# A change to a kernel

A Trainium2 kernel in Tile for eight cores. Each change is traced through the code before it is run; then its result is given, and at the end why.

## The inputs

From the reference program:

~~~python
D_MODEL = 1024
BATCH = 1
SEQ = 512
DEPTH = 1
CHUNK = 64
HEAD_DIM = 64
N_FOX_HEADS = D_MODEL // (2 * HEAD_DIM)
N_SB_HEADS = D_MODEL // (2 * HEAD_DIM)
N_HEADS = N_FOX_HEADS + N_SB_HEADS
D_FOX = N_FOX_HEADS * HEAD_DIM
D_SB = N_SB_HEADS * HEAD_DIM
D_MIX = D_FOX + D_SB
QBLOCK = 128
N_EXPERTS = 16
N_GROUPS = 4
EXPERTS_PER_GROUP = N_EXPERTS // N_GROUPS
TOP_K = 2
D_EXPERT = D_MODEL
EXPERT_BLOCK = 128
DEEPNORM_ALPHA = (2 * DEPTH) ** 0.25
DEEPNORM_BETA = (8 * DEPTH) ** -0.25
LN_EPS = 1e-5
RMS_EPS = 1e-6
N_MOD = 6
SPLIT_POINTS = (D_FOX, 2 * D_FOX, 3 * D_FOX, 4 * D_FOX, 4 * D_FOX + N_FOX_HEADS,
                4 * D_FOX + N_FOX_HEADS + D_SB, 4 * D_FOX + N_FOX_HEADS + 2 * D_SB)
N_IN = 4 * D_FOX + N_FOX_HEADS + 3 * D_SB
kernel_name = "hybrid_fox_stickbreak_grouped_moe_deepnorm"
_drawn_inputs = setup_float32
def setup_float32(seed: int = 0) -> dict:
    key = jax.random.key(0)
    ks = jax.random.split(key, 18)
    f32 = jnp.float32
    nrm = lambda k, shape, s: jax.random.normal(k, shape, f32) * s
    col_scale = jnp.concatenate([jnp.ones((2 * D_FOX,), f32), jnp.full((D_FOX,), DEEPNORM_BETA, f32),
                                 jnp.ones((D_FOX + N_FOX_HEADS + 2 * D_SB,), f32),
                                 jnp.full((D_SB,), DEEPNORM_BETA, f32)])
    return {
        "x": nrm(ks[0], (BATCH, SEQ, D_MODEL), 1.0),
        "c": nrm(ks[1], (BATCH, D_MODEL), 1.0),
        "w_mod": nrm(ks[2], (DEPTH, D_MODEL, N_MOD * D_MODEL), 0.5 * D_MODEL ** -0.5),
        "b_mod": nrm(ks[3], (DEPTH, N_MOD * D_MODEL), 0.02),
        "w_in": nrm(ks[4], (DEPTH, D_MODEL, N_IN), D_MODEL ** -0.5) * col_scale,
        "b_forget": jax.random.uniform(ks[5], (DEPTH, N_FOX_HEADS), f32, 1.0, 5.0),
        "out_norm_g": 1.0 + nrm(ks[6], (DEPTH, D_MIX), 0.02),
        "w_out": nrm(ks[7], (DEPTH, D_MIX, D_MODEL), D_MIX ** -0.5 * DEEPNORM_BETA),
        "ln1_g": 1.0 + nrm(ks[8], (DEPTH, D_MODEL), 0.02),
        "ln1_b": nrm(ks[9], (DEPTH, D_MODEL), 0.02),
        "w_router": nrm(ks[10], (D_MODEL, N_EXPERTS), D_MODEL ** -0.5),
        "b_router": nrm(ks[11], (N_EXPERTS,), 0.01),
        "w_gate": nrm(ks[12], (DEPTH, N_EXPERTS, D_MODEL, D_EXPERT), D_MODEL ** -0.5),
        "w_up": nrm(ks[13], (DEPTH, N_EXPERTS, D_MODEL, D_EXPERT), D_MODEL ** -0.5 * DEEPNORM_BETA),
        "w_down": nrm(ks[14], (DEPTH, N_EXPERTS, D_EXPERT, D_MODEL), D_EXPERT ** -0.5 * DEEPNORM_BETA),
        "ln2_g": 1.0 + nrm(ks[15], (DEPTH, D_MODEL), 0.02),
        "ln2_b": nrm(ks[16], (DEPTH, D_MODEL), 0.02),
    }
def setup_float32(seed=0):
    import zlib
    import numpy as np
    out = dict(_drawn_inputs(seed))
    spreads = {}
    factors = {'out_norm_g': 4.424, 'ln2_g': 2.874, 'ln2_b': 2.858}
    for name, (base, spread) in spreads.items():
        noise = np.random.default_rng([zlib.crc32(name.encode()), seed]).standard_normal(out[name].shape)
        drawn = base * np.exp(spread * noise) if base else spread * noise
        out[name] = __import__('jax').numpy.asarray(drawn.astype(out[name].dtype))
    for name, factor in factors.items():
        out[name] = (out[name] * factor).astype(out[name].dtype)
    return out
def setup_inputs():
    return {k: jnp.asarray(v).astype(jnp.bfloat16) for k, v in setup_float32(0).items()}
~~~

## The kernel

This version passes the check below. Parts that the changes do not touch are left out, as marked.

~~~python
from concourse import mybir
import concourse.bass as bass
from concourse.kernels.custom_comms import mesh
from concourse.dve_ops import TENSOR_MUL_SAT
bf = mybir.dt.bfloat16
f32 = mybir.dt.float32
f16 = mybir.dt.float16
ACT = mybir.ActivationFunctionType
ALU = mybir.AluOpType
AX = mybir.AxisListType
G8 = [list(range(8))]
ALPHA = 2.0 ** 0.25
NEG = -1.0e30
BIG = 3.0e38
i32 = mybir.dt.int32
u32 = mybir.dt.uint32
SYNC = mybir.DependencyInfo(mybir.DependencyClass.Sync, mybir.DependencyReason.DATA)
def input_shard_spec():
    c8 = ("core_a", "core_b", "hbm")
    return {
        "w_gate": (None, None, None, c8),
        "w_up": (None, None, None, c8),
        "w_down": (None, None, c8, None),
    }
def kernel(tc, ins, outs):
    nc = tc.nc
    ds = bass.ds
    pid = nc.partition_id()
    I = {k: ins[k] for k in ins}
    with tc.sbuf_pool(name="sb", bufs=1) as sb:
        early = tc.sbuf_pool(name="early", bufs=1)
        eb = early.__enter__()
        EARLY = {"cT", "wm1", "wm2", "bm1", "bm2", "xs", "wqk", "wv", "bfg", "uT", "qT", "kT", "vv", "gt", "lf", "m1", "m1all", "m2", "m2all", "perm", "pmask",
# ... lines 34 to 37 left out
        def T(shape, dt, name):
            return (eb0 if name in EARLY0 else eb if name in EARLY else sb).tile(shape, dt, name=name)
# ... lines 40 to 70 left out
        def ld(c, out, in_, eng=q):
            late.append(eng.dma_start(out=out, in_=in_))
            cost.append(c)
# ... lines 74 to 112 left out
        gates = [[], [], [], [], []]
        for n in range(len(late)):
# ... lines 115 to 123 left out
            else:
                tc.add_manual_dep(late[n].ins, late[m].ins.name, SYNC, reason="pace")
        first = gates[0]
        def open_gate(lst, ins):
            for d in lst:
                tc.add_manual_dep(d.ins, ins.ins.name, SYNC, reason="pace")
        gp = nc.gpsimd
# ... lines 131 to 143 left out
        def warm(ps_tile, n, after=None):
            for _ in range(n):
                mm = nc.tensor.matmul(ps_tile[:], wz[:, 0:128], wz[:], start=True, stop=True, skip_group_check=True)
                if after is not None:
                    tc.add_manual_dep(mm.ins, after.ins.name, SYNC, reason="keep the PE clock up")
                    after = None
        gp.affine_select(idb[:], onesb[:], pattern=[[1, 128]], compare_op=ALU.is_equal, fill=0.0, base=0, channel_multiplier=-1)
        nc.vector.tensor_copy(idh[:], idb[:])
        gp.affine_select(mfox[:], zb[:], pattern=[[-1, 128]], compare_op=ALU.is_ge, fill=NEG, base=0, channel_multiplier=1)
        gp.affine_select(msb[:], zb[:], pattern=[[1, 128]], compare_op=ALU.is_gt, fill=NEG, base=0, channel_multiplier=-1)
        gp.affine_select(ntri[:], nones[:], pattern=[[-1, 128]], compare_op=ALU.is_ge, fill=0.0, base=0, channel_multiplier=1)
        sc1 = T([128, 8], f32, "sc1")
        cs = T([128, 8], f16, "cs")
# ... lines 157 to 171 left out
        FB = T([128, 512], f32, "FB")
# ... lines 173 to 178 left out
        rs8 = T([128, 8, 1], f32, "rs8")
        tt8 = T([128, 8], f32, "tt8")
        ss8 = T([128, 8], f32, "ss8")
        sq8 = T([128, 8, 64], f32, "sq8")
        nc.vector.memset(smf[:], 1.0)
        gall = sb.tile([128, 4, 32], f32, name="gall")
        x1all = sb.tile([128, 4, 1024], f16, name="x1all")
        xh = sb.tile([128, 4, 512], bf, name="xh")
        cctx = tc.collective(replica_groups=G8, shared_outs=[m1all[:], m2all[:], a2r[:], x1all[:], gall[:], xh[:]], sems=6)
        cc = cctx.__enter__()
        bcast = cc.remote_dma_broadcast_einops
        with tc.psum_pool(name="ps0", bufs=1) as ps, tc.manual_schedule(engines={mybir.EngineType.PE, mybir.EngineType.Activation}):
            def bank(nm, shape, dt=f32, bufs=1):
                return ps.tile(shape, dt, name=nm, bufs=bufs)
            def xpose(k, px, js):
                for j in js:
                    nc.tensor.transpose(px[:, j * 128:(j + 1) * 128], xs[:, j, k * 128:(k + 1) * 128], idb[:])
            pxs = []
            warm(bank("pl", [128, 512], f32, 2), 5)
            for k in range(5):
                nm = ("z0", "z1", "z2", "pv", "pv")[k]
                pxs.append(bank(nm, [128, 512], bf, 2 if nm == "pv" else 1))
                xpose(k, pxs[k], (0, 1))
            warm(bank("pl", [128, 512], f32, 2), 1)
            p1 = bank("of", [128, 2])
            for j in range(2):
# ... lines 205 to 207 left out
            ev = nc.vector.tensor_copy(m1[:], p1[:])
            open_gate(first[1:], ev)
            inc = bcast(m1all[:], m1[:], remote_sem=cc.sems[0], repeat="R p f -> S p R f")
            cc.wait_inc(cc.sems[0], inc, acquire=[m1all[:]])
            sca = T([128, 8], f32, "sca")
            nc.vector.tensor_scalar(sca[:], m1all[:, 4:8, :].rearrange("p r j -> p (r j)"), 1.0, None, ALU.add)
            warm(bank("pl", [128, 512], f32, 2), 3)
            for k in range(5):
                xpose(k, pxs[k], (2, 3))
# ... lines 217 to 245 left out
            for j in range(4):
                L = 512 - j * 128
# ... lines 248 to 253 left out
            def vproj(j):
                pv = bank("pv", [128, 2, 192], f32, 2)
                for i in range(2):
                    for k in range(8):
                        nc.tensor.matmul(pv[:, i, :], uT[:, k, (2 * j + i) * 128:(2 * j + i + 1) * 128], wv[:, k, 0:192], start=(k == 0), stop=(k == 7), skip_group_check=True)
                nc.vector.tensor_copy(vv[:, 2 * j:2 * j + 2, :], pv[:])
            actx = tc.sbuf_pool(name="at", bufs=2)
            at = actx.__enter__()
            def fox_qk(i):
                L = (i + 1) * 128
                pl = bank("pl", [128, 512], f32, 2)
                nc.tensor.matmul(pl[:, i * 128:L], idb[:], mfox[:], start=True, stop=False, skip_group_check=True)
                nc.tensor.matmul(pl[:, 0:L], qT[0:64, i * 128:L], kT[0:64, 0:L], start=False, stop=True, skip_group_check=True)
                nm = at.tile([128, 1], f32, name="nm", bufs=4)
                lg = at.tile([128, 512], f32, name="lg")
                nc.vector.tensor_tensor_reduce(out=lg[:, 0:L], in0=pl[:, 0:L], in1=FB[:, 0:L], scale=-1.0, scalar=BIG, op0=ALU.add, op1=ALU.min, accum_out=nm[:])
                P = at.tile([128, L], f16, name=f"P{i}", bufs=1)
                sl = i
                nc.scalar.activation(P[:, 0:L], lg[:, 0:L], ACT.Exp, bias=nm[:], scale=-1.0, accum_out=smf[:, sl:sl + 1])
                return P
            def fox_t(i, P):
                L = (i + 1) * 128
                pt = bank("pv", [128, 512], f16, 2)
                for j in range(i + 1):
                    nc.tensor.transpose(pt[:, j * 128:(j + 1) * 128], P[:, j * 128:(j + 1) * 128], idh[:])
                PT = at.tile([128, 512], f16, name="PT")
                nc.vector.tensor_copy(PT[:, 0:L], pt[:, 0:L])
                return PT
            def fox_m(i, PT):
                for j in range(i + 1):
                    nc.tensor.matmul(of[:, i, :], PT[:, j * 128:(j + 1) * 128], vv[:, j, 0:64], start=(j == 0), stop=(j == i), skip_group_check=True)
            def sb_acc(j):
                L = 512 - j * 128
                z = pz[j]
                for j2 in range(j, 4):
                    nc.tensor.matmul(z[:, (j2 - j) * 128:L], ntri[:] if j2 == j else nones[:], spT[:, j2, j2 * 128:], start=False, stop=True, skip_group_check=True)
                nc.scalar.activation(wT[:, j, j * 128:], z, ACT.Exp)
# ... lines 291 to 324 left out
            incm = bcast(m2all[:], m2[:], remote_sem=cc.sems[1], repeat="R p f -> S p R f")
            warm(wpl, 6)
            pot = bank("pv", [128, 512], f16, 2)
            a2f = a2a[:].rearrange("p a b -> p (a b)")
            nc.vector.scalar_tensor_tensor(tt8[:], smf[:], 64e-6, smf[:], ALU.mult, ALU.mult)
            nc.scalar.activation(sq8[:, 4:8, :], os_[:], ACT.Square)
            nc.vector.tensor_reduce(ss8[:, 4:8], sq8[:, 4:8, :], AX.X, ALU.add)
            nc.scalar.activation(sq8[:, 0:4, :], of[:], ACT.Square)
            nc.vector.tensor_reduce(ss8[:, 0:4], sq8[:, 0:4, :], AX.X, ALU.add)
            tadd = nc.vector.tensor_tensor(tt8[:], tt8[:], ss8[:], ALU.add)
            nc.scalar.activation(tt8[:], tt8[:], ACT.Ln, scale=1.0 / 64)
            nc.scalar.activation(rs8[:, :, 0], tt8[:], ACT.Exp, scale=-0.5)
            with tc.issue_after(tadd.ins):
                nc.vector.tensor_tensor(gt[:], of[:], gt[:], ALU.mult)
            nc.vector.tensor_tensor(Oa[:, :, 0:64], gt[:], rs8[:, 0:4, :].to_broadcast([128, 4, 64]), ALU.mult)
            for i in range(4):
                nc.scalar.activation(Oa[:, i, 64:128], os_[:, i, :], ACT.Copy, scale=rs8[:, 4 + i, :])
            for i in range(4):
                nc.tensor.transpose(pot[:, i * 128:(i + 1) * 128], Oa[:, i, :], idh[:])
            warm(wpl, 4)
            open_gate(gates[1], nc.vector.tensor_scalar(a2f, pot[:], ongf[:], None, ALU.mult))
            actx.__exit__(None, None, None)
        early0.__exit__(None, None, None)
        inca = bcast(a2r[:], a2a[:], remote_sem=cc.sems[2], rearrange="R p S f -> S p R f")
        cc.wait_inc(cc.sems[1], incm, acquire=[m2all[:]])
        cc.wait_inc(cc.sems[2], inca, acquire=[a2r[:]])
        lb = sb
        gown = eb.tile([64, 32], f32, name="gown")
        nc.vector.memset(gown[:, 21:32], 0.0)
        eps = eb.tile([128, 1], f32, name="eps")
        eps2 = lb.tile([128, 1], f32, name="eps2")
        nc.vector.memset(eps[:], 1e-5)
        nc.vector.memset(eps2[:], 1e-5 / ALPHA ** 2)
        stri = lb.tile([128, 128], f16, name="stri")
        ones1 = lb.tile([128, 128], f16, name="ones1")
        iot = lb.tile([128, 512], f16, name="iot")
        toki = lb.tile([128, 4], i32, name="toki")
        tokr = lb.tile([128, 4], i32, name="tokr")
        tok = lb.tile([128, 4], f16, name="tok")
        esel = lb.tile([4, 4, 128], f16, name="esel")
        ones4 = lb.tile([4, 4, 128], f16, name="ones4")
        bmf = eb.tile([128, 128], f32, name="bmf")
        idf = eb.tile([128, 128], f32, name="idf")
        onek = lb.tile([128, 128], f16, name="onek")
        zer = lb.tile([128, 16], f32, name="zer")
# ... lines 370 to 372 left out
        nc.vector.memset(zer[:], 0.0)
        gp.affine_select(stri[:], ones1[:], pattern=[[-1, 128]], compare_op=ALU.is_ge, fill=0.0, base=0, channel_multiplier=1)
        nc.vector.tensor_scalar(stri[:], stri[:], -1.0, None, ALU.mult)
        gp.iota(iot[:], pattern=[[1, 512]], base=0, channel_multiplier=0, allow_small_or_imprecise_dtypes=True)
        gp.iota(toki[:], pattern=[[16, 4]], base=0, channel_multiplier=1)
        gp.iota(tokr[:], pattern=[[0, 4]], base=0, channel_multiplier=1)
        nc.vector.tensor_scalar(tokr[:], tokr[:], 4, None, ALU.logical_shift_right)
        nc.vector.tensor_scalar(tokr[:], tokr[:], 48, None, ALU.mult)
        nc.vector.tensor_tensor(tok[:], toki[:], tokr[:], ALU.add)
        gp.affine_select(esel[:], ones4[:], pattern=[[1, 4], [0, 128]], compare_op=ALU.is_equal, fill=0.0, base=0, channel_multiplier=-1)
        nc.vector.tensor_copy(idf[:], idb[:])
        nc.vector.tensor_tensor(bmf[:, 0:64], idf[:, 0:64], idf[:, 64:128], ALU.add)
        nc.vector.tensor_scalar(bmf[:, 0:64], bmf[:, 0:64], 1.0 / 1024, None, ALU.mult)
        nc.vector.tensor_copy(bmf[:, 64:128], bmf[:, 0:64])
        xow = lb.tile([128, 4, 64], f16, name="xow")
        osc = lb.tile([64, 2], f32, name="osc")
        eown = eb.tile([128, 1, 16], f32, name="eown")
        nc.vector.tensor_copy(eown[:, 0, :], idf[:, ds(pid * 16, 16)])
        onef = eb.tile([128, 1], f32, name="onef")
        nc.vector.memset(onef[:], 1.0)
        gfc = lb.tile([128, 8], f32, name="gfc")
        shp = lb.tile([128, 8], f32, name="shp")
        scp = lb.tile([128, 8], f32, name="scp")
        one1 = eb.tile([128, 1], f32, name="one1")
        nc.vector.memset(one1[:], 1.0)
        onep = eb.tile([128, 128], f16, name="onep")
        nc.vector.memset(onep[:], 1.0)
        perm = T([128, 8, 128], f16, "perm")
        for k in range(8):
            gp.affine_select(perm[:, k, :].rearrange("p (a b) -> p a b", b=16), onep[:].rearrange("p (a b) -> p a b", b=16), pattern=[[0, 8], [-8, 16]], compare_op=ALU.is_equal, fill=0.0, base=-k, channel_multiplier=1)
        pmask = T([128, 1, 8], f16, "pmask")
        gp.affine_select(pmask[:, 0, :], onep[:, 0:8], pattern=[[-16, 8]], compare_op=ALU.is_ge, fill=0.0, base=0, channel_multiplier=1)
        gp.affine_select(pmask[:, 0, :], pmask[:, 0, :], pattern=[[16, 8]], compare_op=ALU.is_ge, fill=0.0, base=15, channel_multiplier=-1)
        with tc.psum_pool(name="ps3", bufs=1) as ps, tc.sbuf_pool(name="lt", bufs=1) as lt, tc.manual_schedule(engines={mybir.EngineType.PE}):
            x1 = lt.tile([128, 512], f16, name="x1")
            u2own = lt.tile([128, 8, 64], f16, name="u2own")
            gab = lt.tile([128, 512], f32, name="gab")
            mrs = m2all[:].rearrange("p r j -> p (r j)")
            msp = lt.tile([128, 2, 32], f16, name="msp")
            nc.vector.tensor_copy(msp[:, 0, :], mrs)
            nc.vector.tensor_tensor(msp[:, 1, :], mrs, msp[:, 0, :], ALU.subtract)
            pga = ps.tile([128, 512], f32, name="pga")
            for k in range(8):
                h, j = k // 4, k % 4
                for t in range(2):
                    nc.tensor.matmul(pga[h * 64:h * 64 + 64, j * 128:(j + 1) * 128], msp[:, t, k:k + 1].to_broadcast([128, 64]), idh[:], start=(j == 0 and t == 0), stop=(j == 3 and t == 1), skip_group_check=True)
            nc.scalar.activation(gab[:], pga[:], ACT.Identity, bias=one1[:])
            r1 = lt.tile([128, 512], f32, name="r1")
            py = ps.tile([128, 512], f32, name="py")
# ... lines 422 to 425 left out
            ppm = ps.tile([128, 8, 16], f32, name="ppm")
# ... lines 427 to 429 left out
            pms = lt.tile([128, 2, 8, 8], f32, name="pms")
# ... lines 431 to 435 left out
            bsp = lt.tile([128, 8], f32, name="bsp")
# ... lines 437 to 439 left out
            shf = lt.tile([128, 8], f32, name="shf")
            l1f = lb.tile([128, 2, 8, 1], f32, name="l1f")
# ... lines 442 to 448 left out
            wrs = lt.tile([128, 8, 2, 16], f16, name="wrs")
            wrf = lt.tile([128, 8, 16], f32, name="wrf")
            wrb = lt.tile([128, 8, 16], f32, name="wrb")
# ... lines 452 to 456 left out
            lgt = ps.tile([64, 16], f32, name="plg")
            for k in range(8):
                nc.tensor.matmul(lgt[:], shf[:, k:k + 1].to_broadcast([128, 64]), wrb[:, k, :], start=(k == 0), stop=False)
            pm = lt.tile([64, 5], f32, name="pm")
            nc.vector.memset(pm[:, 0:1], 0.0)
            mxt = lt.tile([64, 8], f32, name="mxt")
            nc.vector.memset(mxt[:], 1.0e38)
            mv = lt.tile([128, 2], f32, name="mv")
            mv2 = lt.tile([128, 2], f32, name="mv2")
            rstd = lt.tile([128, 1], f32, name="rstd")
            nmr = lt.tile([128, 1], f32, name="nmr")
            sqj = lt.tile([128, 512], f32, name="sqj")
# ... lines 469 to 471 left out
            pmv = ps.tile([128, 2], f32, name="pmv")
# ... lines 473 to 477 left out
            nc.scalar.activation(rstd[:], rstd[:], ACT.Exp, scale=-0.5)
            open_gate(gates[2], nc.vector.tensor_scalar(x1[:], r1[:], mv2[:, 0:1], rstd[:], ALU.subtract, ALU.mult))
            inc = 0
            for h in range(2):
                for j in range(4):
                    inc += bcast(x1all[:, j, h * 512:(h + 1) * 512], x1[h * 64 + 16 * j:h * 64 + 16 * j + 16, :], remote_sem=cc.sems[3], repeat="R p f -> S (R p) f")
            pxt = ps.tile([128, 2, 4, 64], f16, name="pxt")
            pxv = pxt[:].rearrange("p h k t -> p k h t")
# ... lines 486 to 488 left out
            for k in range(8):
                for t in range(2):
                    nc.tensor.matmul(lgt[:], u2own[:, k, :], wrs[:, k, t, :], start=False, stop=(k == 7 and t == 1))
            sow = lt.tile([128, 2, 4, 16], f32, name="sow")
            for t, v in enumerate((scp, shp)):
                nc.vector.tensor_tensor(sow[:, t], v[:].rearrange("p (k o) -> p k o", o=1)[:, 4:8].to_broadcast([128, 4, 16]), eown[:].to_broadcast([128, 4, 16]), ALU.mult)
            pso = ps.tile([64, 2], f32, name="pso")
            for t in range(2):
                nc.tensor.matmul(pso[:, t:t + 1], sow[:, t].rearrange("p k a -> p (k a)"), onef[:], start=True, stop=True, skip_group_check=True)
            nc.vector.tensor_copy(osc[:], pso[:])
            warm(py, 11)
            nmx = lt.tile([64, 1], f32, name="nmx")
            pr = lt.tile([64, 16], f32, name="pr")
            sm = lt.tile([64, 1], f32, name="sm")
# ... lines 503 to 505 left out
            sel = lt.tile([64, 4, 4], f32, name="sel")
            sl = sel[:].rearrange("p a b -> p (a b)")
            nc.vector.scalar_tensor_tensor(sl, pr[:], sm[:], br[:], ALU.mult, ALU.add)
            pp = lt.tile([64, 4, 6], f32, name="pp")
# ... lines 510 to 512 left out
            gs = lt.tile([64, 4], f32, name="gs")
            nc.vector.tensor_reduce(gs[:], pp[:], AX.X, ALU.max)
            gm = lt.tile([64, 1], f32, name="gm")
            nc.vector.tensor_reduce(gm[:], gs[:], AX.X, ALU.max)
            eq = lt.tile([64, 4], f32, name="eq")
            nc.vector.tensor_scalar(eq[:], gs[:], gm[:], -NEG, ALU.is_equal, ALU.mult)
            nc.vector.tensor_tensor_scan(pm[:, 1:5], eq[:], eq[:], 0.0, ALU.max, ALU.max)
            Mb = lt.tile([64, 4, 1], f32, name="Mb")
            nc.vector.tensor_tensor(Mb[:, :, 0], pm[:, 1:5], pm[:, 0:4], ALU.subtract)
            selm = lt.tile([64, 4, 4], f32, name="selm")
            nc.vector.scalar_tensor_tensor(selm[:], Mb[:].to_broadcast([64, 4, 4]), NEG, sel[:], ALU.add, ALU.add)
            nc.vector.tensor_scalar(gown[:, 16:20], Mb[:, :, 0], 0.0, None, ALU.is_gt)
            mx = lt.tile([64, 8], f32, name="mx")
# ... lines 526 to 528 left out
            rp = lt.tile([64, 16], f32, name="rp")
            nc.vector.match_replace(rp[:], mxt[:], sf, 3.0e30)
            gdone = nc.vector.scalar_tensor_tensor(gown[:, 0:16], rp[:], 3.0e30, pr[:], ALU.is_equal, ALU.mult, accum_out=gown[:, 20:21])
            open_gate(gates[3], gdone)
            inc2 = 0
            for j in range(4):
                inc2 += bcast(gall[:, j, :], gown[16 * j:16 * j + 16, :], remote_sem=cc.sems[4], repeat="R p f -> S (R p) f")
            cc.wait_inc(cc.sems[3], inc, acquire=[x1all[:]])
            cc.wait_inc(cc.sems[4], inc2, acquire=[gall[:]])
            nc.vector.tensor_copy(xow[:].rearrange("p j (k a) -> p j k a", a=16), x1all[:, :, ds(pid * 128, 128)].rearrange("p j (a k) -> p j k a", k=8)[:, :, 4:8, :])
        early.__exit__(None, None, None)
        with tc.psum_pool(name="ps4", bufs=1) as ps, tc.sbuf_pool(name="mo", bufs=1) as mo, tc.manual_schedule(engines={mybir.EngineType.PE}):
            PG = [ps.tile([128, 512], f32, name=f"pg{i}") for i in range(2)]
            PU = [ps.tile([128, 512], f32, name=f"pu{i}") for i in range(2)]
            PY = [ps.tile([128, 512], f32, name=f"py{i}") for i in range(2)]
            xsT = mo.tile([128, 8, 1024], bf, name="xsT")
            GB = mo.tile([128, 4, 1024], bf, name="GB")
            CW = (5, 3)
            ych = [mo.tile([128, 1024, CW[h]], bf, name=f"y{h}") for h in range(2)]
            Mh = mo.tile([128, 4, 4], f16, name="Mh")
            evg = nc.vector.tensor_copy(Mh[:], gall[:, :, 16:20].rearrange("p j g -> p g j"))
            pc = ps.tile([128, 2, 16], f32, name="mi")
            nc.tensor.matmul(pc[:, 0, :], ones1[:], Mh[:].rearrange("p g j -> p (g j)"), start=True, stop=True, skip_group_check=True)
            nc.tensor.matmul(pc[:, 1, :], stri[:], Mh[:].rearrange("p g j -> p (g j)"), start=False, stop=True, skip_group_check=True)
            warm(PY[0], 5)
            incl = mo.tile([128, 16], f32, name="incl")
            nc.vector.tensor_tensor_scan(incl[:], pc[:, 0, :], zer[:], 0.0, ALU.add, ALU.add)
            ctl = mo.tile([1, 8], i32, name="ctl")
            pt_ = mo.tile([128, 4, 4], f32, name="pt_")
            nc.vector.tensor_tensor(pt_[:].rearrange("p g j -> p (g j)"), pc[:, 1, :], incl[:], ALU.add)
            nc.vector.tensor_tensor(pt_[:], pt_[:], Mh[:], ALU.mult)
            pos = mo.tile([128, 4], f32, name="pos")
            nc.vector.tensor_reduce(pos[:], pt_[:].rearrange("p g j -> p j g"), AX.X, ALU.add)
            P = mo.tile([128, 4, 512], f16, name="P")
# ... lines 563 to 566 left out
            cn = mo.tile([1, 4], f32, name="cn")
            nc.vector.tensor_copy(cn[:], ev)
            nc.vector.tensor_tensor(cn[:, 1:4], ev[:, 1:4], ev[:, 0:3], ALU.subtract)
            nc.vector.tensor_scalar(cn[:], cn[:], 1.0, None, ALU.max)
            nc.vector.tensor_copy(ctl[:, 0:4], cn[:])
            pxo = [PU[1][0:64, 0:256], PG[1][0:64, 0:256]]
            for j in range(4):
                for h in range(2):
                    nc.tensor.matmul(pxo[h], xow[:, j, :], P[:, j, h * 256:h * 256 + 256], start=(j == 0), stop=(j == 3))
            xos = mo.tile([64, 512], bf, name="xos")
            xoa = nc.scalar.activation(xos[:, 256:512], pxo[1], ACT.Identity, bias=osc[:, 1:2], scale=osc[:, 0:1])
            xoe = nc.vector.tensor_scalar(xos[:, 0:256], pxo[0], osc[:, 0:1], osc[:, 1:2], ALU.mult, ALU.add)
            tc.declare_no_dep(xoe.ins, xoa.ins, reason="other columns of the same tile")
            incx = 0
            for k in range(4):
                incx += bcast(xh[:, k, :], xos[16 * k:16 * k + 16, :], remote_sem=cc.sems[5], repeat="R p f -> S (R p) f")
            cc.wait_inc(cc.sems[5], incx, acquire=[xh[:]])
            with tc.issue_after(xoe.ins):
                gp.memset(xsT[:, :, 512:1024], 0.0)
                gp.memset(GB[:, :, 512:1024], 0.0)
            g4 = mo.tile([128, 4, 4], f16, name="g4")
            g4f = mo.tile([128, 4, 4], f32, name="g4f")
            nc.vector.tensor_reduce(g4f[:], gall[:, :, 0:16].rearrange("p j (g e) -> p j e g", e=4), AX.X, ALU.add)
            rg = mo.tile([128, 4, 1], f32, name="rg")
            nc.vector.reciprocal(rg[:], gall[:, :, 20:21])
            nc.vector.tensor_tensor(g4[:], g4f[:], rg[:].to_broadcast([128, 4, 4]), ALU.mult)
            pgs = ps.tile([4, 512], f32, name="mi")
            for j in range(4):
                nc.tensor.matmul(pgs[:], g4[:, j, :], P[:, j, :], start=(j == 0), stop=(j == 3))
            gsT = mo.tile([4, 512], f16, name="gsT")
            nc.vector.tensor_copy(gsT[:], pgs[:])
            def gate_bcast(e):
                pb = PY[e % 2]
                nc.tensor.matmul(pb[:], esel[:, e, :], gsT[:], start=True, stop=True)
                nc.scalar.activation(GB[:, e, 0:512], pb[:], ACT.Copy)
            for e in range(4):
                gate_bcast(e)
            for k in range(4):
                px = (PG if k % 2 == 0 else PU)[k // 2 % 2]
                for j in range(4):
                    nc.tensor.matmul(px[:], x1all[:, j, :].rearrange("p (a k) -> p k a", k=8)[:, k, :], P[:, j, :], start=(j == 0), stop=(j == 3))
                if k % 2 == 0:
                    lastv = nc.vector.tensor_scalar(xsT[:, k, 0:512], px[:], scp[:, k:k + 1], shp[:, k:k + 1], ALU.mult, ALU.add)
                else:
                    lastx = nc.scalar.activation(xsT[:, k, 0:512], px[:], ACT.Identity, bias=shp[:, k:k + 1], scale=scp[:, k:k + 1])
                    if k == 1:
                        open_gate(gates[4], lastx)
            cctx.__exit__(None, None, None)
            with tc.issue_after(lastx.ins):
                nc.scalar.preload_act_table_set("silu_and_others")
            nreg, ain, vin = [None] * 4, [None] * 4, [None] * 4
            sP, sV, sA = [0] * 4, [0] * 4, [0] * 4
            def ld_size(eng, lst, g):
                n = eng.value_load(ctl[0:1, g:g + 1], min_val=1, max_val=512)
                lst[g] = eng.shape_register(g)
                eng.move_shape([lst[g]], [[(1, n), (1, 1), (1, 1), (1, 1)]])
            def ld_start(eng, lst, g):
                lst[g] = eng.value_load(ctl[0:1, 3 + g:4 + g], min_val=0, max_val=512)
            def ld_later(g, e, silu, mul):
                gg = g + 1 + e // 2 if g == 0 else 3
                if (g, e) in ((0, 0), (0, 2), (1, 0)):
                    ld_size(nc.tensor, nreg, gg)
                    with tc.issue_after(silu.ins):
                        ld_size(nc.scalar, ain, gg)
                    with tc.issue_after(mul.ins):
                        ld_size(nc.vector, vin, gg)
                elif (g, e) in ((0, 1), (0, 3), (1, 1)):
                    with tc.issue_after(silu.ins):
                        ld_start(nc.scalar, sA, gg)
                    if gg > 1:
                        with tc.issue_after(mul.ins):
                            ld_start(nc.vector, sV, gg)
            ld_size(nc.tensor, nreg, 0)
            with tc.issue_after(lastx.ins):
                ld_size(nc.scalar, ain, 0)
            with tc.issue_after(lastv.ins):
                ld_size(nc.vector, vin, 0)
                ld_start(nc.vector, sV, 1)
            with tc.issue_after(lastv.ins):
                for g in (2, 3):
                    ld_start(nc.gpsimd, sP, g)
            Pown = mo.tile([128, 4, 64], f16, name="Pown")
            nc.vector.tensor_copy(Pown[:], P[:, :, ds(pid * 64, 64)])
            z = ps.tile([128, 512], f32, name="z")
            zv = [z[:, 0:320].rearrange("p (t c) -> p t c", c=5), z[:, 320:512].rearrange("p (t c) -> p t c", c=3)]
            idxp = mo.tile([128, 4], u32, name="idxp")
            Pp = mo.tile([128, 4, 4, 128], f16, name="Pp")
            last = {}
            def stage(g):
                if g == 0:
                    return [xsT[:, k, 0:512] for k in range(4)] + [xh[:, k, :] for k in range(4)], GB[:, :, 0:512]
                xg = mo.tile([128, 8, 512], bf, name="xg", bufs=2)
                gbt = mo.tile([128, 4, 512], bf, name="gbt", bufs=2)
                if g == 1:
                    nc.vector.tensor_copy(xg[:], xsT[:, :, ds(sV[g], 512)])
                    nc.vector.tensor_copy(gbt[:], GB[:, :, ds(sV[g], 512)])
                else:
                    gp.tensor_copy(xg[:], xsT[:, :, ds(sP[g], 512)])
                    gp.tensor_copy(gbt[:], GB[:, :, ds(sP[g], 512)])
                return [xg[:, k, :] for k in range(8)], gbt[:]
            def gate_up(g, e, src, gb, hT):
                sr = nreg[g]
                pg = PG[e % 2]
                for k in range(8):
                    nc.tensor.matmul(pg[:].shape_from_register(sr), wg[:, 4 * g + e, k, :], src[k].shape_from_register(sr), start=(k == 0), stop=(k == 7))
                pu = PU[e % 2]
                for k in range(8):
                    nc.tensor.matmul(pu[:].shape_from_register(sr), wu[:, 4 * g + e, k, :], src[k].shape_from_register(sr), start=(k == 0), stop=(k == 7))
                si = mo.tile([128, 512], bf, name="si", bufs=3)
                last["silu"] = nc.scalar.activation(si[:].shape_from_register(ain[g]), pg[:].shape_from_register(ain[g]), ACT.Silu)
                nc.vector.custom_op(TENSOR_MUL_SAT, out=si[:].shape_from_register(vin[g]), in0=si[:].shape_from_register(vin[g]), in1=gb[:, e, :].shape_from_register(vin[g]), s0=BIG, s1=-BIG)
                mul = nc.vector.custom_op(TENSOR_MUL_SAT, out=hT[:, e, :].shape_from_register(vin[g]), in0=pu[:].shape_from_register(vin[g]), in1=si[:].shape_from_register(vin[g]), s0=BIG, s1=-BIG)
                ld_later(g, e, last["silu"], mul)
            def down(g, c, py, hT, on_dve):
                sr = nreg[g]
                for e in range(4):
                    nc.tensor.matmul(py[:].shape_from_register(sr), wd[:, 4 * g + e, c * 128:(c + 1) * 128], hT[:, e, :].shape_from_register(sr), start=(e == 0), stop=(e == 3))
                yo = ych[c // 5]
                if on_dve:
                    ev = nc.vector.tensor_scalar(yo[:, ds(sV[g], 512), c % 5], py[:], gfc[:, c:c + 1], None, ALU.mult)
                else:
                    ev = last["ev"] = nc.scalar.activation(yo[:, ds(sA[g], 512), c % 5], py[:], ACT.Copy, scale=gfc[:, c:c + 1])
                for oc, o in evs:
                    if oc != c:
                        tc.declare_no_dep(ev.ins, o.ins, reason="other columns of the same tile")
                evs.append((c, ev))
            evs = []
            hT = mo.tile([128, 4, 512], bf, name="hT", bufs=2)
            srcg = stage(0)
            nc.vector.tensor_copy(xsT[:, 4:8, 0:512], xh[:])
            nxt = stage(1)
            for e in range(4):
                gate_up(0, e, *srcg, hT)
            for g in range(3):
                srcg = nxt
                if g < 2:
                    nxt = stage(g + 2)
                hn = mo.tile([128, 4, 512], bf, name="hT", bufs=2)
                for e, cs_ in enumerate(((0, 5), (1, 6), (2, 7), (3, 4))):
                    gate_up(g + 1, e, *srcg, hn)
                    for n, c in enumerate(cs_):
                        down(g, c, PY[n], hT, c >= 5)
                hT = hn
                if g == 0:
                    for j in range(4):
                        nc.vector.tensor_copy(Pp[:, j].rearrange("p i (r a) -> p i r a", a=16), P[:, j, :].rearrange("p (r i a) -> p i r a", i=4, a=16))
            rvt = mo.tile([128, 8, 512], bf, name="xg", bufs=2)
            rvf = rvt[:].rearrange("p a f -> p (a f)")
            rv = [rvf[:, 0:2560].rearrange("p (r t) -> p r t", r=8), rvf[:, 2560:4096].rearrange("p (r t) -> p r t", r=8)]
            fat = mo.tile([128, 4, 1024], bf, name="xg", bufs=2)
            ctx2 = tc.collective(replica_groups=G8, shared_outs=[rvt[:], fat[:]], sems=6)
            c2 = ctx2.__enter__()
            for n, c in enumerate((5, 0, 6, 1, 7, 2, 3, 4)):
                down(3, c, (PG + PU + PY)[n % 6], hT, c >= 5 or c == 3)
            with tc.issue_after(last["ev"].ins):
                nc.scalar.preload_act_table_set("natural_log_exp_and_others")
            pzr = ps.tile([128, 8, 64], f32, name="mi")
            for c in range(8):
                for j in range(4):
                    nc.tensor.matmul(pzr[:, c, :], x1all[:, j, c * 128:(c + 1) * 128], Pown[:, j, :], start=(c == 0 and j == 0), stop=(j == 3), skip_group_check=True)
            zrun = mo.tile([128, 2, 512], f32, name="gbt", bufs=2)
            zr = zrun[:, 0].rearrange("p (c t) -> p c t", t=64)
            un = zrun[:, 1]
            nc.vector.tensor_tensor(zr, pzr, l1f[:, 0].to_broadcast([128, 8, 64]), ALU.mult)
            nc.vector.tensor_tensor(zr, zr, l1f[:, 1].to_broadcast([128, 8, 64]), ALU.add)
            pix = PG[1][:, 0:4]
            for i in range(4):
                for j in range(4):
                    nc.tensor.matmul(pix[:, i:i + 1], Pp[:, j, i, :], tok[:, j:j + 1], start=(i == 0 and j == 0), stop=(j == 3), skip_group_check=True)
            nc.vector.tensor_copy(idxp[:], pix)
            zs = mo.tile([128, 8, 64], f16, name="zs")
            sq = mo.tile([128, 8, 64], f16, name="sq")
            zt, st, se = PY[0], PY[1], PU[0]
            for h in (1, 0):
                c0, c1 = (0, 5) if h == 0 else (5, 8)
                cr = list(range(c0, c1))
                inc = c2.remote_dma_broadcast_einops(rv[h], ych[h][:, 0:512, :].rearrange("p a c -> p (a c)"), remote_sem=c2.sems[h], rearrange="R p (S t) -> S p R t")
                c2.wait_inc(c2.sems[h], inc, acquire=[rv[h]])
                if h:
                    warm(PG[0], 5)
                for R in range(8):
                    nc.tensor.matmul(zv[h].rearrange("p t c -> p (t c)"), idb[:], rv[h][:, R, :], start=(h == 1 and R == 0), stop=(R == 7), skip_group_check=True)
                nc.vector.tensor_tensor(zs[:, c0:c1], zv[h].rearrange("p t c -> p c t"), zr[:, c0:c1], ALU.add)
                nc.scalar.activation(sq[:, c0:c1], zs[:, c0:c1], ACT.Square)
                for d in range(2):
                    for c in cr:
                        nc.tensor.matmul(st[64 * d:64 * d + 64, 0:1], zs[:, c, :], onek[:, 0:1], start=(c == 5), stop=(c == 4), skip_group_check=True)
                for c in cr:
                    d = c // 4
                    nc.tensor.matmul(zt[64 * d:64 * d + 64, (c % 4) * 128:(c % 4) * 128 + 128], zs[:, c, :], idh[:], start=True, stop=True, skip_group_check=True)
                for d in range(2):
                    for c in cr:
                        nc.tensor.matmul(se[64 * d:64 * d + 64, 0:1], sq[:, c, :], onek[:, 0:1], start=(c == 5), stop=(c == 4), skip_group_check=True)
            mn = mo.tile([128, 1], f32, name="mn")
            va = mo.tile([128, 2], f32, name="va")
            rs = mo.tile([128, 1], f32, name="rs")
            fo = mo.tile([128, 512], bf, name="fo")
# ... lines 764 to 783 left out
~~~

## The check

Each version is built for the chip and then run in the instruction-level simulator with its race detector on. The run must end, and the outputs must be finite and agree with the reference within bounds. A version can fail by a data race, a semaphore race, a deadlock, NaN or inf, wrong values, a read of memory that it has not written, or a refusal by the build. The simulator fills memory that was never written with NaN and refuses most reads of bytes that still belong to an earlier tile. Tile gives a tile its slot at its first write; tiles of one tag take their slots in the order in which the code first writes them, while other ready work may be reordered; a deadlock over slots is found when the kernel is built.

## Change 1, to the kernel above

~~~diff
--- before.py
+++ after.py
@@ -179,11 +179,12 @@
         rs8 = T([128, 8, 1], f32, "rs8")
         tt8 = T([128, 8], f32, "tt8")
         ss8 = T([128, 8], f32, "ss8")
-        sq8 = T([128, 8, 64], f32, "sq8")
         nc.vector.memset(smf[:], 1.0)
         gall = sb.tile([128, 4, 32], f32, name="gall")
         x1all = sb.tile([128, 4, 1024], f16, name="x1all")
-        xh = sb.tile([128, 4, 512], bf, name="xh")
+        NL = 2
+        NR = 8 - NL
+        xh = sb.tile([128, NR, 512], bf, name="xh")
         cctx = tc.collective(replica_groups=G8, shared_outs=[m1all[:], m2all[:], a2r[:], x1all[:], gall[:], xh[:]], sems=6)
         cc = cctx.__enter__()
         bcast = cc.remote_dma_broadcast_einops
@@ -327,6 +328,7 @@
             pot = bank("pv", [128, 512], f16, 2)
             a2f = a2a[:].rearrange("p a b -> p (a b)")
             nc.vector.scalar_tensor_tensor(tt8[:], smf[:], 64e-6, smf[:], ALU.mult, ALU.mult)
+            sq8 = at.tile([128, 512], f32, name="lg")[:].rearrange("p (s d) -> p s d", d=64)
             nc.scalar.activation(sq8[:, 4:8, :], os_[:], ACT.Square)
             nc.vector.tensor_reduce(ss8[:, 4:8], sq8[:, 4:8, :], AX.X, ALU.add)
             nc.scalar.activation(sq8[:, 0:4, :], of[:], ACT.Square)
@@ -384,8 +386,8 @@
         nc.vector.tensor_tensor(bmf[:, 0:64], idf[:, 0:64], idf[:, 64:128], ALU.add)
         nc.vector.tensor_scalar(bmf[:, 0:64], bmf[:, 0:64], 1.0 / 1024, None, ALU.mult)
         nc.vector.tensor_copy(bmf[:, 64:128], bmf[:, 0:64])
-        xow = lb.tile([128, 4, 64], f16, name="xow")
-        osc = lb.tile([64, 2], f32, name="osc")
+        xow = lb.tile([128, 4, 16 * NR], f16, name="xow")
+        osc = lb.tile([16 * NR, 2], f32, name="osc")
         eown = eb.tile([128, 1, 16], f32, name="eown")
         nc.vector.tensor_copy(eown[:, 0, :], idf[:, ds(pid * 16, 16)])
         onef = eb.tile([128, 1], f32, name="onef")
@@ -489,10 +491,10 @@
             for k in range(8):
                 for t in range(2):
                     nc.tensor.matmul(lgt[:], u2own[:, k, :], wrs[:, k, t, :], start=False, stop=(k == 7 and t == 1))
-            sow = lt.tile([128, 2, 4, 16], f32, name="sow")
+            sow = lt.tile([128, 2, NR, 16], f32, name="sow")
             for t, v in enumerate((scp, shp)):
-                nc.vector.tensor_tensor(sow[:, t], v[:].rearrange("p (k o) -> p k o", o=1)[:, 4:8].to_broadcast([128, 4, 16]), eown[:].to_broadcast([128, 4, 16]), ALU.mult)
-            pso = ps.tile([64, 2], f32, name="pso")
+                nc.vector.tensor_tensor(sow[:, t], v[:].rearrange("p (k o) -> p k o", o=1)[:, NL:8].to_broadcast([128, NR, 16]), eown[:].to_broadcast([128, NR, 16]), ALU.mult)
+            pso = ps.tile([16 * NR, 2], f32, name="pso")
             for t in range(2):
                 nc.tensor.matmul(pso[:, t:t + 1], sow[:, t].rearrange("p k a -> p (k a)"), onef[:], start=True, stop=True, skip_group_check=True)
             nc.vector.tensor_copy(osc[:], pso[:])
@@ -535,7 +537,7 @@
                 inc2 += bcast(gall[:, j, :], gown[16 * j:16 * j + 16, :], remote_sem=cc.sems[4], repeat="R p f -> S (R p) f")
             cc.wait_inc(cc.sems[3], inc, acquire=[x1all[:]])
             cc.wait_inc(cc.sems[4], inc2, acquire=[gall[:]])
-            nc.vector.tensor_copy(xow[:].rearrange("p j (k a) -> p j k a", a=16), x1all[:, :, ds(pid * 128, 128)].rearrange("p j (a k) -> p j k a", k=8)[:, :, 4:8, :])
+            nc.vector.tensor_copy(xow[:].rearrange("p j (k a) -> p j k a", a=16), x1all[:, :, ds(pid * 128, 128)].rearrange("p j (a k) -> p j k a", k=8)[:, :, NL:8, :])
         early.__exit__(None, None, None)
         with tc.psum_pool(name="ps4", bufs=1) as ps, tc.sbuf_pool(name="mo", bufs=1) as mo, tc.manual_schedule(engines={mybir.EngineType.PE}):
             PG = [ps.tile([128, 512], f32, name=f"pg{i}") for i in range(2)]
@@ -550,7 +552,8 @@
             pc = ps.tile([128, 2, 16], f32, name="mi")
             nc.tensor.matmul(pc[:, 0, :], ones1[:], Mh[:].rearrange("p g j -> p (g j)"), start=True, stop=True, skip_group_check=True)
             nc.tensor.matmul(pc[:, 1, :], stri[:], Mh[:].rearrange("p g j -> p (g j)"), start=False, stop=True, skip_group_check=True)
-            warm(PY[0], 5)
+            warm(PG[1], 3)
+            warm(PU[1], 2)
             incl = mo.tile([128, 16], f32, name="incl")
             nc.vector.tensor_tensor_scan(incl[:], pc[:, 0, :], zer[:], 0.0, ALU.add, ALU.add)
             ctl = mo.tile([1, 8], i32, name="ctl")
@@ -569,16 +572,16 @@
             nc.vector.tensor_tensor(cn[:, 1:4], ev[:, 1:4], ev[:, 0:3], ALU.subtract)
             nc.vector.tensor_scalar(cn[:], cn[:], 1.0, None, ALU.max)
             nc.vector.tensor_copy(ctl[:, 0:4], cn[:])
-            pxo = [PU[1][0:64, 0:256], PG[1][0:64, 0:256]]
+            pxo = [PU[1][0:16 * NR, 0:256], PG[1][0:16 * NR, 0:256]]
             for j in range(4):
                 for h in range(2):
                     nc.tensor.matmul(pxo[h], xow[:, j, :], P[:, j, h * 256:h * 256 + 256], start=(j == 0), stop=(j == 3))
-            xos = mo.tile([64, 512], bf, name="xos")
+            xos = mo.tile([16 * NR, 512], bf, name="xos")
             xoa = nc.scalar.activation(xos[:, 256:512], pxo[1], ACT.Identity, bias=osc[:, 1:2], scale=osc[:, 0:1])
             xoe = nc.vector.tensor_scalar(xos[:, 0:256], pxo[0], osc[:, 0:1], osc[:, 1:2], ALU.mult, ALU.add)
             tc.declare_no_dep(xoe.ins, xoa.ins, reason="other columns of the same tile")
             incx = 0
-            for k in range(4):
+            for k in range(NR):
                 incx += bcast(xh[:, k, :], xos[16 * k:16 * k + 16, :], remote_sem=cc.sems[5], repeat="R p f -> S (R p) f")
             cc.wait_inc(cc.sems[5], incx, acquire=[xh[:]])
             with tc.issue_after(xoe.ins):
@@ -594,23 +597,21 @@
             for j in range(4):
                 nc.tensor.matmul(pgs[:], g4[:, j, :], P[:, j, :], start=(j == 0), stop=(j == 3))
             gsT = mo.tile([4, 512], f16, name="gsT")
-            nc.vector.tensor_copy(gsT[:], pgs[:])
+            open_gate(gates[4], nc.vector.tensor_copy(gsT[:], pgs[:]))
             def gate_bcast(e):
                 pb = PY[e % 2]
                 nc.tensor.matmul(pb[:], esel[:, e, :], gsT[:], start=True, stop=True)
                 nc.scalar.activation(GB[:, e, 0:512], pb[:], ACT.Copy)
-            for e in range(4):
-                gate_bcast(e)
-            for k in range(4):
-                px = (PG if k % 2 == 0 else PU)[k // 2 % 2]
+            for k in range(NL):
+                px = (PG[0], PU[0])[k]
                 for j in range(4):
                     nc.tensor.matmul(px[:], x1all[:, j, :].rearrange("p (a k) -> p k a", k=8)[:, k, :], P[:, j, :], start=(j == 0), stop=(j == 3))
-                if k % 2 == 0:
+                if k == 0:
                     lastv = nc.vector.tensor_scalar(xsT[:, k, 0:512], px[:], scp[:, k:k + 1], shp[:, k:k + 1], ALU.mult, ALU.add)
                 else:
                     lastx = nc.scalar.activation(xsT[:, k, 0:512], px[:], ACT.Identity, bias=shp[:, k:k + 1], scale=scp[:, k:k + 1])
-                    if k == 1:
-                        open_gate(gates[4], lastx)
+            for e in range(4):
+                gate_bcast(e)
             cctx.__exit__(None, None, None)
             with tc.issue_after(lastx.ins):
                 nc.scalar.preload_act_table_set("silu_and_others")
@@ -646,7 +647,6 @@
                 for g in (2, 3):
                     ld_start(nc.gpsimd, sP, g)
             Pown = mo.tile([128, 4, 64], f16, name="Pown")
-            nc.vector.tensor_copy(Pown[:], P[:, :, ds(pid * 64, 64)])
             z = ps.tile([128, 512], f32, name="z")
             zv = [z[:, 0:320].rearrange("p (t c) -> p t c", c=5), z[:, 320:512].rearrange("p (t c) -> p t c", c=3)]
             idxp = mo.tile([128, 4], u32, name="idxp")
@@ -654,7 +654,7 @@
             last = {}
             def stage(g):
                 if g == 0:
-                    return [xsT[:, k, 0:512] for k in range(4)] + [xh[:, k, :] for k in range(4)], GB[:, :, 0:512]
+                    return [xsT[:, k, 0:512] for k in range(NL)] + [xh[:, k, :] for k in range(NR)], GB[:, :, 0:512]
                 xg = mo.tile([128, 8, 512], bf, name="xg", bufs=2)
                 gbt = mo.tile([128, 4, 512], bf, name="gbt", bufs=2)
                 if g == 1:
@@ -675,7 +675,7 @@
                 si = mo.tile([128, 512], bf, name="si", bufs=3)
                 last["silu"] = nc.scalar.activation(si[:].shape_from_register(ain[g]), pg[:].shape_from_register(ain[g]), ACT.Silu)
                 nc.vector.custom_op(TENSOR_MUL_SAT, out=si[:].shape_from_register(vin[g]), in0=si[:].shape_from_register(vin[g]), in1=gb[:, e, :].shape_from_register(vin[g]), s0=BIG, s1=-BIG)
-                mul = nc.vector.custom_op(TENSOR_MUL_SAT, out=hT[:, e, :].shape_from_register(vin[g]), in0=pu[:].shape_from_register(vin[g]), in1=si[:].shape_from_register(vin[g]), s0=BIG, s1=-BIG)
+                mul = last["mul"] = nc.vector.custom_op(TENSOR_MUL_SAT, out=hT[:, e, :].shape_from_register(vin[g]), in0=pu[:].shape_from_register(vin[g]), in1=si[:].shape_from_register(vin[g]), s0=BIG, s1=-BIG)
                 ld_later(g, e, last["silu"], mul)
             def down(g, c, py, hT, on_dve):
                 sr = nreg[g]
@@ -693,10 +693,12 @@
             evs = []
             hT = mo.tile([128, 4, 512], bf, name="hT", bufs=2)
             srcg = stage(0)
-            nc.vector.tensor_copy(xsT[:, 4:8, 0:512], xh[:])
-            nxt = stage(1)
+            gp.tensor_copy(xsT[:, NL:8, 0:512], xh[:])
             for e in range(4):
                 gate_up(0, e, *srcg, hT)
+                if e == 0:
+                    with tc.issue_after(last["mul"].ins):
+                        nxt = stage(1)
             for g in range(3):
                 srcg = nxt
                 if g < 2:
@@ -707,9 +709,11 @@
                     for n, c in enumerate(cs_):
                         down(g, c, PY[n], hT, c >= 5)
                 hT = hn
-                if g == 0:
-                    for j in range(4):
-                        nc.vector.tensor_copy(Pp[:, j].rearrange("p i (r a) -> p i r a", a=16), P[:, j, :].rearrange("p (r i a) -> p i r a", i=4, a=16))
+                if g == 1:
+                    with tc.issue_after(last["mul"].ins):
+                        for j in range(4):
+                            nc.vector.tensor_copy(Pp[:, j].rearrange("p i (r a) -> p i r a", a=16), P[:, j, :].rearrange("p (r i a) -> p i r a", i=4, a=16))
+                        nc.vector.tensor_copy(Pown[:], P[:, :, ds(pid * 64, 64)])
             rvt = mo.tile([128, 8, 512], bf, name="xg", bufs=2)
             rvf = rvt[:].rearrange("p a f -> p (a f)")
             rv = [rvf[:, 0:2560].rearrange("p (r t) -> p r t", r=8), rvf[:, 2560:4096].rearrange("p (r t) -> p r t", r=8)]
@@ -734,8 +738,8 @@
                 for j in range(4):
                     nc.tensor.matmul(pix[:, i:i + 1], Pp[:, j, i, :], tok[:, j:j + 1], start=(i == 0 and j == 0), stop=(j == 3), skip_group_check=True)
             nc.vector.tensor_copy(idxp[:], pix)
-            zs = mo.tile([128, 8, 64], f16, name="zs")
-            sq = mo.tile([128, 8, 64], f16, name="sq")
+            zss = mo.tile([128, 4, 8, 64], f16, name="gbt", bufs=2)
+            zs, sq = zss[:, 0], zss[:, 1]
             zt, st, se = PY[0], PY[1], PU[0]
             for h in (1, 0):
                 c0, c1 = (0, 5) if h == 0 else (5, 8)
~~~

### Trace

1. The hunks, in order.
 - `sq8` leaves `T(...)`; `NL = 2`, `NR = 6`; `xh` becomes [128, 6, 512] bf.
 - `sq8` becomes a view of a fifth `lg` tile in pool `at` (bufs=2).
 - `xow` [128, 4, 96], `osc` [96, 2], `sow` [128, 2, 6, 16], `pso` [96, 2]; the `xow` copy slices `NL:8`.
 - `warm(PY[0], 5)` becomes `warm(PG[1], 3)` and `warm(PU[1], 2)`.
 - `pxo` takes 96 partitions, `xos` is [96, 512], six broadcasts go on `cc.sems[5]`.
 - `gates[4]` opens on the `gsT` copy; the `px` loop has two trips and precedes `gate_bcast`.
 - `Pown` and `Pp` copies move to g == 1; `stage(0)` takes 2 + 6 slices; the `xh` copy goes to GpSimd; `stage(1)` follows `gate_up(0, 0)`.
 - `zs`, `sq` become views of a `gbt` tile.

2. `sq8` on tag `lg`. The four `fox_qk` tiles take slots 0, 1, 0, 1, so the fifth takes slot 0 again. Could its first writer, the Square of `os_`, wait for something behind it? Each old `lg` is read by the Exp in `fox_qk`, which stands earlier in the fixed Activation order. 512 f32 viewed as 8 x 64 is 2048 B, the slot size. Each half is written before the `tensor_reduce` that reads it, and `actx.__exit__` comes after. No cycle and no unwritten read. The calls of `fox_qk` are left out, but their number does not alter the argument.

3. Index map of the wider exchange. A rank's 128 columns split as `(a k)`, a = 16, k = 8. The slice `[:, :, NL:8, :]` gives [128, 4, 6, 16], equal to `xow` seen as `p j (k a)`. So `xow` column 16k + a holds feature 8(16·pid + a) + 2 + k. `osc` row 16k + a is the sum over p of `scp[p, 2+k] * eown[p, a]`, and `eown` picks p = 16·pid + a: the same feature. Broadcast k = 0 sends rows 0:16 and k = 5 sends rows 80:96; eight ranks fill the 128 partitions of `xh[:, k, :]`, partition 16R + a. That is the layout of `xsT[:, 2+k]`. The first two chunks come from `px` with k = 0, 1. `stage(0)` then returns eight slices in k order, matching `wg[:, ..., k, :]`.

4. Legality of 96 rows. `pso` is `lhsT` [128, 96] by [128, 1]; `pxo` is [128, 96] by [128, 256] into one bank each. All start at partition 0. Scale and bias `osc` are [96, 1], matching the 96 rows of `xos`. `sow` operands are [128, 6, 1] and [128, 1, 16] broadcast to [128, 6, 16]. Nothing breaks here.

5. The count on `cc.sems[5]`. `incx` adds the return of each of six broadcasts and the wait uses that sum, with one waiter and one use of that semaphore. `cc.sems[3]` already carries eight broadcasts in the same form. The wait acquires all of `xh[:]`. Its new reader, `gp.tensor_copy(xsT[:, NL:8, 0:512], xh[:])`, stands after that wait, so the acquired tile orders it.

6. PSUM columns that nobody writes. `down` reads `py[:]` in full, while its matmul writes only the register's count of columns. Which full-width write covers each bank now? `PY[0]` and `PY[1]`: `gate_bcast` writes all 512 columns for e = 0..3, before `down(0, ...)`. `PG[0]`, `PU[0]`: `px` for k = 0 and 1. `PG[1]`, `PU[1]` formerly had `px` for k = 2 and 3, now removed, and `down(3, c, (PG + PU + PY)[n % 6], ...)` reads both fully. The new `warm(PG[1], 3)` and `warm(PU[1], 2)` write [128, 512] with `start=True`, so no column is unwritten. `pxo` then restarts its region with `start=(j == 0)`, after the warms in the fixed PE order. As the Trainium skill's PSUM page has it, a starting matmul clears bits rather than data, so the columns outside `pxo` keep the warm values. The garbage columns of `ych` past a group's end are overwritten by the next group; group 3's lie past the used 0:512 columns.

7. `gates[4]` now waits on the `gsT` copy, which needs `pgs`, itself from `g4` and `P`. Neither needs the weights nor `xh`, and the PE order places `pgs` behind `pxo`. A queue holding those loads before the `xos` broadcasts would still be released, because `gsT` does not depend on the broadcasts. No cycle. Lines 115-123, which build the gates, are left out.

8. `gate_bcast` after `lastx`. The silu preload is tied to `lastx`, so the Copy activations into `GB` may run on either side of it. The ScalarE page states copy is filler in every set, and `down` already uses Copy between Silus.

9. `stage(1)` after `gate_up(0, 0)`. It reads `sV[1]`, loaded by `ld_start(nc.vector, sV, 1)` before, and `xsT` columns from the GpSimd copy and memset, and `GB` from ScalarE. These are cross-engine reads of tracked tiles, so Tile supplies the waits. `mul` of (0, 0) needs `srcg`, `gb`, `PU[0]` and `si`, none from `stage(1)`; the edge closes no loop. `xg` first writes stay in the order stage 1, 2, 3, `rvt`, `fat`. `stage(2)` on GpSimd reads what the same engine wrote; program order is no barrier between Q7 cores, but Tile tracks the dependency.

10. GpSimd copy legality: [128, 6, 512] bf16 on both sides, SBUF only, no PSUM. Its destination 0:512 is disjoint from the memset's 512:1024, and `gate_up(0, ...)` reads only `xsT[:, 0:2]`.

11. `Pown`, `Pp`. Both are now written at g == 1 behind the `mul` of `gate_up(2, 3)`. Their readers, `pzr` and `pix`, come after `down(3, ...)`. `P` is the only tile of its tag in `mo`, and these copies are among its reads, so no other tile takes its slot before them. Every reader follows its writer in program order.

12. `zss` on `gbt`. Order: stage 1 slot A, stage 2 B, stage 3 A, `zrun` B, `zss` A. Slot A frees when `gate_up(3, ...)` has used `gb`; `zs` is written after that. `zrun` is first written by the `zr` product, which the `zs` add reads, so `zrun` is always first. Sizes: 4·8·64·2 = 4096 B, equal to `gbt` and `zrun`. Only `[:, 0]` and `[:, 1]` are used, both written. Indexing `zs[:, c0:c1]` works on a view. Lines 764 to 783 are left out.

13. Space. `xh` grows 2048 B, `xow` 256 B, `sow` 256 B; `sq8` gives back 2048 B in its pool, `zs` and `sq` 2048 B in `mo`. The total cannot be formed, and the net growth in a phase is about 0.5 KiB at most if `sq8` was early.

14. Weighing. The riskiest new access is the full read of `PG[1]` and `PU[1]` in `down(3, ...)`, closed by the two new `warm` lines. The fifth `gbt` tile is next, closed by the `zr` operand of the `zs` add. Space is the remaining doubt. The version is expected to pass.

Verdict before the run: it passes the check (chance of passing: 83 in 100).

### Result

The version passed the check.

## Why change 1 passed

A near version read memory that it had not written, or went out of bounds:

~~~text
concourse.bass_interp.WorkerFailure: Worker process crashed during simulation: 1 (exit code 1), 2 (exit code 1), 3 (exit code 1), 4 (exit code 1), 5 (exit code 1), 6 (exit code 1), 7 (exit code 1), 8 (exit code 1)
Worker 1 raised RuntimeError: Attempt to read data for psum tensor pg1_903 (id: 43) accessed memory that's potentially conflicting with
- py_715 (line 423, id: 36)
(The other workers' errors are in this exception's `raised`, and on stderr.)
~~~

From that version to this one:

~~~diff
--- before.py
+++ after.py
@@ -553,5 +553,6 @@
             nc.tensor.matmul(pc[:, 0, :], ones1[:], Mh[:].rearrange("p g j -> p (g j)"), start=True, stop=True, skip_group_check=True)
             nc.tensor.matmul(pc[:, 1, :], stri[:], Mh[:].rearrange("p g j -> p (g j)"), start=False, stop=True, skip_group_check=True)
-            warm(PY[0], 5)
+            warm(PG[1], 3)
+            warm(PU[1], 2)
             incl = mo.tile([128, 16], f32, name="incl")
             nc.vector.tensor_tensor_scan(incl[:], pc[:, 0, :], zer[:], 0.0, ALU.add, ALU.add)
~~~

The riskiest access is the full-width evacuation in `down`: `nc.scalar.activation(yo[...], py[:], ...)` reads all 512 columns, while its matmul writes only `py[:].shape_from_register(sr)`, that is, the group's token count. A bank passed to `down` therefore needs an earlier full write.

`PY[0]` and `PY[1]` get one from `gate_bcast`; `PG[0]` and `PU[0]` get one from the two `px` trips. `PG[1]` and `PU[1]` lost theirs when the `px` loop shrank to `NL` trips, because `pxo` covers only 96 partitions by 256 columns. `down(3, c, (PG + PU + PY)[n % 6], ...)` still reads both: n = 1 (c = 0) and n = 7 (c = 4) use `PG[1]`, and n = 3 (c = 1) uses `PU[1]`.

The lines `warm(PG[1], 3)` and `warm(PU[1], 2)` write all 512 columns first. The near version differs only there, with `warm(PY[0], 5)`. Its message reports a read of `pg1` touching bytes still held by `py` from the earlier PSUM pool. The message does not name the instruction; likely it is the ScalarE evacuation at n = 1. `PU[1]` would have been exposed in the same way, not run.

The rule comes from the check's statement and the message: most reads of bytes that still belong to an earlier tile are refused, as this one was.

On a chip. No chip run of this version is shown, and a pass in the simulator leaves that open.

The trace in hindsight. The forecast was right. Step 6 decided it: it listed which full-width write covers each of the six banks, found that `PG[1]` and `PU[1]` had lost theirs, and closed on the two `warm` lines. The near version's message confirms this for `PG[1]`. Step 2 rested on the left-out calls of `fox_qk`, step 7 on the left-out gate construction, and step 13 on the left-out pool membership of `sq8`. The pass settles these for the build and simulator: space fits, the slots of `lg` and `gbt` do not deadlock, and `gates[4]` opens.

To carry over. When a loop that fills whole PSUM banks is shortened, list every bank whose later reader takes more columns than its own register-shaped matmul writes, and find the full-width write that still precedes that read.
